# A change to a kernel

A Trainium2 kernel in raw Bass. Each change is traced through the code before it is run; then its result is given, and at the end why.

## The inputs

From the reference program:

~~~python
D_MODEL = 1024
BATCH = 1
SEQ = 256
DEPTH = 2
GRID_W = 64
N_BRANCH = 4
BRANCH_W = 256
HEAD_DIM = 64
ATT_HEADS = 4
ATT_KV_HEADS = 2
ATT_BLOCK = 128
ROPE_THETA = 10000.0
QK_EPS = 1e-6
RW_HEADS = 4
RW_DECAY_LORA = 64
RW_A_LORA = 64
RW_G_LORA = 128
RW_GN_EPS = 64e-5
RW_SIZES = (BRANCH_W, BRANCH_W, BRANCH_W, RW_DECAY_LORA, RW_DECAY_LORA, RW_A_LORA, RW_G_LORA)
RW_COLS = sum(RW_SIZES)
S5_GROUP = 16
S5_GROUPS = BRANCH_W // S5_GROUP
S5_STATE = 64
ML_HEADS = 4
ML_CHUNK = 64
ML_CONV_W = 5
IN_SIZES = (ATT_HEADS * HEAD_DIM, ATT_KV_HEADS * HEAD_DIM, ATT_KV_HEADS * HEAD_DIM, RW_COLS, BRANCH_W,
            2 * BRANCH_W, BRANCH_W, 2 * ML_HEADS, 2 * ML_HEADS, BRANCH_W)
IN_COLS = sum(IN_SIZES)
D_FF = 2816
N_EXPERTS = 8
TOP_K = 2
D_FF_EXPERT = 3584
N_DENSE = (DEPTH + 1) // 2
N_MOE = DEPTH // 2
ALPHA = (2 * DEPTH) ** 0.25
BETA = (8 * DEPTH) ** -0.25
LN_EPS = 1e-5
kernel_name = 'hybrid_gated_parallel_encoder'
~~~

The reference program's inputs, by name, type and shape:

~~~text
x: float32 [1, 256, 1024]
w_in: float32 [2, 1024, 2896]
b_in: float32 [2, 2896]
att_gq: float32 [2, 64]
att_gk: float32 [2, 64]
rw_mix: float32 [2, 2, 1088]
rw_w0: float32 [2, 2, 256]
rw_w2: float32 [2, 2, 64, 256]
rw_a0: float32 [2, 256]
rw_a2: float32 [2, 64, 256]
rw_g2: float32 [2, 128, 256]
rw_kk: float32 [2, 256]
rw_ka: float32 [2, 256]
rw_rk: float32 [2, 4, 64]
rw_ln_g: float32 [2, 256]
rw_ln_b: float32 [2, 256]
s5_lam_re: float32 [2, 2, 16, 64]
s5_lam_im: float32 [2, 2, 16, 64]
s5_log_dt: float32 [2, 2, 16]
s5_b_re: float32 [2, 16, 64, 16]
s5_b_im: float32 [2, 16, 64, 16]
s5_c_re: float32 [2, 2, 16, 16, 64]
s5_c_im: float32 [2, 2, 16, 16, 64]
s5_d: float32 [2, 256]
s5_glu_w: float32 [2, 256, 256]
s5_glu_b: float32 [2, 256]
ml_conv_w: float32 [2, 5, 512]
ml_conv_b: float32 [2, 512]
ml_ib: float32 [2, 2, 4]
ml_fb: float32 [2, 2, 4]
w_gate: float32 [2, 4, 1024, 1024]
b_gate: float32 [2, 4, 1024]
w_branch: float32 [2, 4, 256, 1024]
w_out: float32 [2, 1024, 1024]
ln1_g: float32 [2, 1024]
ln1_b: float32 [2, 1024]
ffn_w1: float32 [1, 1024, 2816]
ffn_w3: float32 [1, 1024, 2816]
ffn_w2: float32 [1, 2816, 1024]
moe_router: float32 [1, 1024, 8]
moe_w1: float32 [1, 8, 1024, 3584]
moe_w3: float32 [1, 8, 1024, 3584]
moe_w2: float32 [1, 8, 3584, 1024]
ln2_g: float32 [2, 1024]
ln2_b: float32 [2, 1024]
~~~

## The kernel

This version passes the check below. Parts that the changes do not touch are left out, as marked.

~~~python
from contextlib import ExitStack
import numpy as np
import concourse.bass as bass
from concourse import mybir
from concourse.alu_op_type import AluOpType as ALU
F32 = mybir.dt.float32
I32 = mybir.dt.int32
U32 = mybir.dt.uint32
ACT = mybir.ActivationFunctionType
AX = mybir.AxisListType.X
P = 128
T = 256
TT = T // P
D = 1024
KT = D // P
DEPTH = 2
# ... lines 17 to 25 left out
ALPHA = (2 * DEPTH) ** 0.25
# ... lines 27 to 31 left out
RING = 4
EX_RING = 7
UNIT = 3 * KT * P
PITCH = T + 4
NTILE = 23
(U0, Q0, K0, V0, R0, RK0, RV0, WD, GL, AIF, MQ0, MV0, MO0) = (0, 2, 4, 5, 6, 8, 10, 12, 13, 14, 15, 19, 21)
# ... lines 38 to 43 stand in the diff
BRANCHES = [br for br, k in MERGE_UNITS if k == 4]
EX_STEPS = DFE // P
STRIP = 64
# ... lines 47 to 49 left out
PV = {}
# ... lines 51 to 55 left out
PM = {}
for _name, _n in [("a2", W), ("g2", W), ("w2", W), ("bre", 2 * P), ("bim", 2 * P), ("cre", 512), ("cim", 512),
                  ("glu", 2 * W), ("router", KT * NE)]:
    PM[_name] = (sum(n for _, n in PM.values()), _n)
NPM = sum(n for _, n in PM.values())
CO = {}
# ... lines 62 to 68 stand in the diff
def constants():
    c = np.zeros((P, NCO), np.float32)
    def put(name, a):
        at, n = CO[name]
        c[:, at:at + n] = np.asarray(a, np.float32).reshape(P, n)
# ... lines 74 to 95 left out
    for d in range(2):
        for lev in range(6):
            s = 1 << lev
            pair = j // (2 * s) == i // (2 * s)
# ... lines 100 to 111 left out
    put("tie", np.broadcast_to([1e6] + [NE - 1 - e for e in range(1, NE)], (P, NE)))
    put("places", np.broadcast_to(np.concatenate([k * np.array(PLACES) for k in (1, 2, 3)]), (P, 3 * NE)))
    put("turn", np.broadcast_to(TURN, (P, NE)))
# ... lines 115 to 121 stand in the diff
    shape = list(a.shape)
    shape[axis] = n
    return a.to_broadcast(shape)
def encoder(nc, A):
    with ExitStack() as ctx:
# ... lines 127 to 130 left out
        banks = [ctx.enter_context(nc.psum_tensor(f"bank{i}", [P, 512], F32)) for i in range(8)]
        RB = 6
        ring = sb("ring", [P, RING, UNIT])
        x_tok = sb("x_tok", [P, TT, D])
        xT = sb("xT", [P, KT, T])
# ... lines 136 to 149 left out
        arena = sb("arena", [P, ARENA])
        def area(at, *shape):
            n = int(np.prod(shape))
            assert at + n <= ARENA, (at, shape)
            v = arena[:, at:at + n]
            if len(shape) == 1:
                return v
            names = "abcde"[:len(shape)]
            return v.rearrange(f"p ({' '.join(names)}) -> p {' '.join(names)}", **dict(zip(names, shape)))
        def C(name, k=0, n=None):
            at, m = CO[name]
            return cst[:, at + k:at + (m if n is None else k + n)]
        def V(name, k=0, n=1):
            at, _ = PV[name]
            return pv[:, at + k:at + k + n]
        def M(name, k=0, n=None):
            at, m = PM[name]
# ... lines 167 to 169 left out
        S = {n: sem(n) for n in (
# ... lines 171 to 174 left out
            "rw_sq", "rw_ss", "rw_bonus", "rw_V", "rw_cum", "rw_exp", "rw_feat", "rw_tok", "rw_M", "rw_CT", "rw_P",
            "rw_X", "rw_XT", "rw_Z", "rw_U", "rw_Y", "rw_S", "rw_yc", "rw_ysq", "rw_rs", "rw_done",
            "s5_par", "s5_mag", "s5_c", "s5_bu", "s5_rn", "s5_fr", "s5_cos", "s5_sin", "s5_prod", "s5_read", "s5_poly", "s5_th", "s5_g",
# ... lines 178 to 184 stand in the diff
            "ys_ready", "yT_turned", "ys_lo", "ys_hi",
            "z_filled", "z_init", "z_added", "selw_turned", "y_part", "xs_staged", "xg_gathered",
            "xg_moved", "part_filled")}
        slot_loaded = [sem(f"slot{i}_loaded") for i in range(RING)]
        extra_loaded = [sem(f"extra{i}_loaded") for i in range(EX_RING - RING)]
        issued = {}
        def inc(ins, name):
            issued[name] = issued.get(name, 0) + 1
            return ins.then_inc(S[name], 1)
        def stepper(eng, own):
            def step(ins, name=None, hold=True):
                name = name or own
                inc(ins, name)
                if hold:
                    eng.wait_ge(S[name], issued[name])
            return step
        units = {}
        stream = []
        def slot(u):
            return ring[:, u % RING, :]
        def add_unit(key, src, shape):
            u = len(stream)
            n = int(np.prod(shape))
            names = "abc"[:len(shape)]
            dst = slot(u)[:, 0:n].rearrange(f"p ({' '.join(names)}) -> p {' '.join(names)}",
                                            **dict(zip(names, shape)))
            units[key] = u
            stream.append((key, src, dst))
        first_ff = {}
        for L in range(DEPTH):
            for k, (j, n) in enumerate(IN_UNITS):
                add_unit(("in", L, k), A["w_in"][L, j:j + n].rearrange("n p c -> p n c"), (n, D))
            for br, k in MERGE_UNITS:
# ... lines 218 to 220 left out
                else:
                    add_unit(("branch", L, br), A["w_branch"][L, br], (2, D))
            for k in range(4):
                add_unit(("out", L, k), A["w_out"][L, k], (2, D))
# ... lines 225 to 231 stand in the diff
            u = units[key]
            pe.wait_ge(slot_loaded[u % RING], 16 * slot_uses(u))
            return stream[u][2]
        jobs, job_at = [], {}
        unfilled, filled_at = [], {}
        unit_end = {}
        used_before = {}
# ... lines 239 to 295 left out
        def sums_done(L, br, k):
            return 16 * L + 4 * BRANCHES.index(br) + k + 1
        extra = [area(UNIT * k, UNIT) for k in range(EX_RING - RING)]
# ... lines 299 to 304 stand in the diff
        sel, selw, selwT = area(15396, TT, CAP), area(18640, TT, P), area(15780, T)
        ro = area(16036, 40, 16)
        logitsT = area(16800, T)
        CAPP = 96
        yT = area(17100, 2, KT, CAPP)
# ... lines 310 to 317 stand in the diff
            elif kt % 2 == 0 and tt:
                name, value = ("xT_ready", 4 * (call - 1) + 3) if kt < 4 else ("xT_ready_dve", 2 * (call - 1) + 1)
                eng.wait_ge(S[name], value + kt % 4 // 2)
# ... lines 321 to 328 stand in the diff
        HIDDEN_BANK, HIDDEN_LAST = (0, 1, 0, 1, 0, 1, 4), (3, 3, 2, 2, 2, 2, 7)
        ACTIVE_H = ff_h.rearrange("p a b -> p (a b)")[:, 0:EX_RING * CAP].rearrange("p (a b) -> p a b", a=EX_RING)
# ... lines 331 to 340 left out
        def _(pe):
            releases = {}
            def open_bank(name, release, count=None, bank=None):
                n = len(jobs)
                releases[release] = count or releases.get(release, 0) + 1
                if bank is None:
                    if n >= RB:
                        pe.wait_ge(S[jobs[n - RB][0]], jobs[n - RB][1])
# ... lines 349 to 360 left out
            def unit_ends(key, name):
                unit_end[units[key]] = (name, issued[name])
# ... lines 363 to 378 left out
            def project_first(tt, kts):
                w = unit_wait(pe, ("in", 1, 0))
                if tt == 0 and kts[0] == 0:
                    open_bank(("in", 1, 0), "p_ready", bank=6)
                for kt in kts:
                    wait_xT(pe, 2, tt, kt)
                    for j in range(2):
                        last = mm(banks[6][:, j * T + tt * P:j * T + (tt + 1) * P], w[:, j, kt * P:(kt + 1) * P],
                                  xT[:, kt, tt * P:(tt + 1) * P], start=(tt == kt == j == 0), stop=(kt == KT - 1),
                                  skip_group_check=True)
# ... lines 389 to 391 left out
            def hidden_first(tt, kts):
                u0 = first_ff[0]
                for i in range(2):
                    if tt == 0 and kts[0] == 0:
                        pe.wait_ge(slot_loaded[i], 16 * slot_uses(u0 + i))
                    for g in range(2):
                        for kt in kts:
                            if i == g == 0:
                                wait_xT(pe, 1, tt, kt)
                            last = mm(banks[6 + i][:, g * T + tt * P:g * T + (tt + 1) * P],
                                      ring[:, i, (g * KT + kt) * P:(g * KT + kt + 1) * P],
# ... lines 403 to 409 stand in the diff
                for kt in kts:
                    wait_xT(pe, 3, tt, kt)
                    for c in range(0, P, STRIP):
                        o = tt * P + c
                        last = mm(banks[6][c:c + STRIP, tt * NE:(tt + 1) * NE], xT[:, kt, o:o + STRIP],
                                  M("router", kt * NE, NE), start=(tt == kt == 0), stop=(kt == KT - 1),
# ... lines 416 to 427 stand in the diff
                for k, (j0, n) in list(enumerate(IN_UNITS))[L:]:
                    if j:
                        w = unit_wait(pe, ("in", L, k))
# ... lines 431 to 433 left out
                    for i in range(n):
                        if j == 1:
                            unit_wait(pe, ("in", L, k))
# ... lines 437 to 667 left out
            def s5_read(L, n):
                d, half = n // 2, n % 2
# ... lines 670 to 672 left out
                for k in range(4):
                    for i in range(4):
                        col = (0, 1, 2, 2)[k]
                        last = mm(banks[6 + half][32 * i:32 * i + 32, 0:T],
                                  s5_cc[:, col, (d * S5T + half * 4 + i) * 32:(d * S5T + half * 4 + i + 1) * 32],
                                  s5_pr[k][:, i, :], start=(d == 0 and k == 0), stop=(d == 1 and k == 3),
                                  skip_group_check=True)
# ... lines 680 to 760 left out
            def branch(L, br, quarters, halves=(0, 1), bank=None):
                w = unit_wait(pe, ("branch", L, br))
# ... lines 763 to 780 left out
            def out_projection(L):
                b = [banks[job_at["out", L, k]] for k in range(4)]
                for u in range(4):
                    w = unit_wait(pe, ("out", L, u))
                    pe.wait_ge(S["mg_done"], 4 * L + u + 1)
# ... lines 786 to 788 left out
                    for c, k in order:
                        kt = 2 * u + c
                        last = mm(b[k][:, :], merged[:, kt, (k // 2) * P:(k // 2 + 1) * P],
                                  w[:, c, (k % 2) * 512:(k % 2 + 1) * 512], start=False, stop=(kt == KT - 1),
                                  skip_group_check=True)
                        if kt == KT - 1:
                            fill(last)
                    if u < 3:
                        inc(last, "unit_used")
                    unit_ends(("out", L, u), "unit_used" if u < 3 else "bank_filled")
# ... lines 799 to 838 stand in the diff
                z_start(range(0, 2))
                pe.wait_ge(S["ro_done"], 1)
                b = open_bank(("rank",), "dve_freed", bank=7)
# ... lines 842 to 847 left out
            def z_start(parts):
                for k in parts:
                    residual(banks[2 + k], k // 2, k % 2, False).then_inc(S["z_filled"], 1)
            def experts():
# ... lines 852 to 869 left out
                def block(it, at, n):
                    loads = pe.snap(at * 16)
                    steps = pe.snap(at * EX_RING)
                    def hidden(s):
                        sem_, before = ex_loaded[s]
                        pe.wait_ge(sem_, loads + 16 * (before + 1))
                        pe.wait_ge(S["h_ready"], steps + (h0 + s - HIDDEN_LAST[s] + 1))
                        strips(ex_slot[s], xg, banks[HIDDEN_BANK[s]], n)
                    def down(s):
                        pe.wait_ge(S["h_ready"], steps + (h0 + s + 1))
                        for dt in range(KT):
                            for c in range(0, P, STRIP):
                                o = 2 * D + dt * P + c
                                last = mm(banks[2 + dt // 4][c:c + STRIP, dt % 4 * CAP:dt % 4 * CAP + n],
                                          ex_slot[s][:, o:o + STRIP], ACTIVE_H[:, s, 0:n],
                                          start=(s == 0 and dt % 4 == 0), stop=(s == EX_RING - 1),
                                          skip_group_check=True)
                        last.then_inc(S["unit_used"], 1)
# ... lines 888 to 949 left out
            def strips(w, rhs, bank, n):
                for g in range(2):
                    for kt in range(KT):
                        for c in range(0, P, STRIP):
                            at = (g * KT + kt) * P + c
# ... lines 955 to 985 left out
        def flat(a):
            return a.rearrange("p a b -> p (a b)")
        @block.scalar
        def _(act):
# ... lines 990 to 1048 left out
            def s5_tables(L, part):
                q = lambda k: s5_q[:, k, :]
                if part == 0:
                    act.wait_ge(S["s5_par"], 3 * L + 1)
                    step(f(q(1), V("ldt", 0, 16), ACT.Exp), "s5_mag")
                if part == 1:
                    act.wait_ge(S["s5_par"], 3 * L + 2)
                    step(f(q(5), q(2), ACT.Exp), "s5_mag")
                    act.wait_ge(S["s5_par"], 3 * L + 3)
                    step(f(q(9), q(8), ACT.Sin, scale=3.14159250), "s5_mag")
                    step(f(q(11), q(8), ACT.Abs), None)
                    step(f(q(10), q(11), ACT.Sin, scale=-3.14159250, bias=HALFPI), "s5_mag")
# ... lines 1061 to 1206 left out
            def norm(k, scale):
                f(small[:, 60:61], C("ones", 0, 1), ACT.Sqrt)
                for tt in range(TT):
                    if tt and k < 3:
                        read_xT(k + 1, ((0, 0, (0, 1)),))
                    act.wait_ge(S["ln_sum"], TT * k + tt + 1)
# ... lines 1213 to 1216 left out
            def gate_hidden(s, i, n, bank, first=False, before=0):
                act.wait_ge(S["h_filled"], before + (s + 1))
                if not first:
# ... lines 1220 to 1234 stand in the diff
                for k, kt in enumerate(kts):
                    f(xg[:, kt, :], banks[bank][:, k * CAP:(k + 1) * CAP], ACT.Identity, scale=ln_cols[:, 2, 0, kt:kt + 1],
                      bias=ln_cols[:, 2, 1, kt:kt + 1]).then_inc(S["xg_ready"], 1)
# ... lines 1238 to 1244 left out
                with act.Fori(0, passes) as ps:
                    for e in range(NE):
                        it = act.snap(ps * NE + e)
                        steps = act.snap(it * EX_STEPS)
                        at = act.snap(it * BLOCKS)
                        for s in range(EX_STEPS):
                            b = s // EX_RING
                            if s % EX_RING == 0:
                                if b or e:
                                    act.wait_ge(S["xg_gathered"], at + b)
# ... lines 1255 to 1259 left out
                nc.scalar.copy(ys[0:CAP, 0:512], banks[0][0:CAP, :]).then_inc(S["ys_lo"], 1)
            act.dma_start(pv[:, :], A["pv"][0]).then_inc(S["pv_loaded"], 16)
            act.dma_start(cst[:, 0:EARLY], A["cst"][:, 0:EARLY]).then_inc(S["early_loaded"], 16)
            act.wait_ge(S["x_hi_loaded"], 16)
            act.dma_start(pm[:, :], A["pm"][0]).then_inc(S["pm_loaded"], 16)
# ... lines 1265 to 1286 left out
        def _(dve):
# ... lines 1288 to 1330 left out
            def s5_tables(L, part):
# ... lines 1332 to 1569 left out
            def s5(L):
                q = lambda k: s5_q[:, k, :]
                s5_fraction(L, 0)
                for n in range(4):
                    cos, sin = s5_cos[n % 2], s5_sin[n % 2]
                    d, half = n // 2, n % 2
# ... lines 1576 to 1621 left out
            def mlstm(L):
# ... lines 1623 to 1636 left out
                def weights(h):
                    dve.wait_ge(S["ml_E"], 4 * L + h + 1)
                    dve.wait_ge(S["ml_S"], 4 * L + h + 1)
                    pair = lambda a: a.rearrange("p a b c -> p a (b c)")
# ... lines 1641 to 1677 left out
            def products(L, br, quarters):
                for k in quarters:
                    b = bank_of(dve, ("br", L, br, k))
                    dve.wait_ge(S["mg_gate"], gates_done(L, br, k))
                    dst = flat(merged[:, 2 * k:2 * k + 2, :])
                    t = mg_t if br else mg_t0
                    step(stt(dst if br == 2 else t, gate_chunk(br, k), 1.0, b[:, :], ALU.add, ALU.mult), "mg_sum")
# ... lines 1685 to 1701 stand in the diff
                            o = slice(hf * 512, (hf + 1) * 512)
                            step(stt(x_tok[:, tt, o], sums(tt, hf), ln_mv[:, tt, 0:1], ln_gb[:, 0, o], ALU.subtract,
                                     ALU.mult), hold=hf == 1)
                    dve.wait_ge(S["ln_sd"], TT * k + tt + 1)
                    step(nc.vector.reciprocal(ln_rstd[:, tt:tt + 1], ln_rstd[:, tt:tt + 1]))
                    for hf in range(2):
                        o = slice(hf * 512, (hf + 1) * 512)
                        if k == 3:
                            step(stt(x_tok[:, tt, o], x_tok[:, tt, o], ln_rstd[:, tt:tt + 1], ln_gb[:, 1, o], ALU.mult,
                                     ALU.add), "ln_done", hold=False)
# ... lines 1712 to 1735 stand in the diff
                b = bank_of(dve, ("logits",))
                step(cp(R(1), b[:, 0:16]), "dve_freed")
                for tt in range(TT):
# ... lines 1739 to 1769 left out
            counts, key, place = ro[:, 11, 0:NE], ro[:, 28, 0:NE], ro[:, 28, NE:2 * NE]
# ... lines 1771 to 1804 left out
            def experts():
# ... lines 1806 to 1817 left out
                def expert(it, e):
                    steps = dve.snap(it * EX_STEPS)
                    at = dve.snap(it * BLOCKS)
                    y = yT[:, e % 2, :, :]
                    for s in range(EX_STEPS):
                        b, i = s // EX_RING, s % EX_RING
                        bank = banks[HIDDEN_BANK[i]]
# ... lines 1825 to 1867 left out
                for n, (bank, kts) in enumerate(FIRST_GATHERS[0:2]):
                    dve.wait_ge(S["xg_filled"], n + 1)
                    for k, kt in enumerate(kts):
                        normed(xg, kt, banks[bank][:, k * CAP:(k + 1) * CAP]).then_inc(S["xg_ready"], 1)
                dve.wait_ge(S["xg_ready"], KT)
# ... lines 1873 to 1879 left out
                with dve.Fori(0, passes) as ps:
                    for e in range(NE):
                        expert(dve.snap(ps * NE + e), e)
                    ts(rank9, rank9, PASS, None, ALU.subtract).then_inc(S["rank_moved"], 1)
# ... lines 1884 to 1887 left out
                cp(ys[0:CAP, 512:D], banks[1][0:CAP, :]).then_inc(S["ys_hi"], 1)
# ... lines 1889 to 1895 left out
            for L in range(DEPTH):
# ... lines 1897 to 1901 left out
                norm(2 * L, lambda tt, hf: bank_of(dve, ("out", L, 2 * tt + hf))[:, :], 0.5, "ln_z")
                if L == 0:
                    dve.wait_ge(S["ln_cols_loaded"], 16)
# ... lines 1905 to 1911 stand in the diff
                    router()
                    experts()
                    norm(3, final_sums, 1.0)
        @block.sync
        def _(sp):
            def load(u, end=None):
                _, src, dst = stream[u]
                if u >= RING:
                    name, value = unit_end[u - RING]
                    sp.wait_ge(S[name], value)
                sp.dma_start(dst, src).then_inc(slot_loaded[u % RING], 16)
            first = stream[0][2]
            sp.dma_start(xT[:, 0:4, :], A["xT"][:, 0:4, :]).then_inc(S["x_lo_loaded"], 16)
# ... lines 1925 to 1942 stand in the diff
                if s >= len(extra):
                    name, value = unit_end[first_ff[1] + s - len(extra) - RING]
                    sp.wait_ge(S[name], value)
                sp.dma_start(ex_slot[s], A["moe"][0, s]).then_inc(ex_loaded[s][0], 16)
            def expert_unit(steps, s, src):
                sp.wait_ge(S["unit_used"], steps + (used_before["experts"] + s - EX_RING + 1))
                sp.dma_start(ex_slot[s % EX_RING], src).then_inc(ex_loaded[s % EX_RING][0], 16)
            all_units = A["moe"].rearrange("e s p c -> (e s) p c")
            def one_pass(ps):
                for s in range(EX_RING, EX_STEPS):
                    expert_unit(ps * (NE * EX_STEPS), s, A["moe"][0, s])
                for e in range(1, NE):
                    unit = sp.value_load(ex_id[0:1, e:e + 1], min_val=0, max_val=NE - 1) * EX_STEPS
                    with sp.Fori(0, BLOCKS) as b:
                        steps = sp.snap((ps * NE + e) * EX_STEPS + b * EX_RING)
                        for i in range(EX_RING):
                            sp.wait_ge(S["unit_used"], steps + (used_before["experts"] + i - EX_RING + 1))
# ... lines 1960 to 1962 left out
            sp.wait_ge(S["passes_ready"], 1)
            sp.wait_ge(S["ids_ready"], 1)
# ... lines 1965 to 1971 left out
            for n in range(2 * TT):
                tt, o = n // 2, slice((n % 2) * 512, (n % 2 + 1) * 512)
                sp.wait_ge(S["ln_done"], n + 1)
                sp.dma_start(A["out"][tt * P:(tt + 1) * P, o], x_tok[:, tt, o]).then_inc(S["stored"], 16)
            sp.wait_ge(S["stored"], 16 * 2 * TT)
        @block.gpsimd
        def _(pool):
            nc.gpsimd.memset(proj[:, :, 0:2], 0.0)
            nc.gpsimd.memset(proj[:, :, 2 + T:PITCH], 0.0).then_inc(S["pads_zeroed"], 1)
            pool.dma_start(ln_cols[:, :, :, :], A["ln_cols"]).then_inc(S["ln_cols_loaded"], 16)
            pool.wait_ge(S["ml_done"], 1)
            pool.dma_start(pv[:, :], A["pv"][1]).then_inc(S["pv2_loaded"], 16)
            pool.dma_start(pm[:, :], A["pm"][1]).then_inc(S["pm2_loaded"], 16)
            pool.wait_ge(S["mg_done"], 4)
# ... lines 1986 to 1988 left out
            pool.dma_start(ln_gb[:, :, :], A["ln"].partition_broadcast(P)).then_inc(S["lnp_loaded"], 16)
# ... lines 1990 to 2008 left out
def tables(a):
    f = np.float32
    cols = in_columns()
    flat = cols.reshape(-1)
# ... lines 2013 to 2025 left out
    out["w_out"] = a["w_out"].reshape(DEPTH, 4, 2, P, D).transpose(0, 1, 3, 2, 4)
    def mlp(w1, w3, w2):
# ... lines 2028 to 2034 stand in the diff
                               for n in ("ln1", "ln2")]).transpose(3, 0, 1, 2)
    out["xT"] = a["x"][0].T.reshape(KT, P, T).transpose(1, 0, 2)
# ... lines 2037 to 2039 left out
    for L in range(DEPTH):
        def put(name, x, table=pv, at=PV):
            o, n = at[name]
            table[L, :, o:o + n] = x
# ... lines 2044 to 2056 left out
        for name, key in (("a0", "rw_a0"), ("kk", "rw_kk"), ("ka", "rw_ka"), ("rk", "rw_rk"), ("lng", "rw_ln_g"),
                          ("lnb", "rw_ln_b"), ("s5d", "s5_d"), ("glub", "s5_glu_b"), ("lre", "s5_lam_re"),
                          ("lim", "s5_lam_im"), ("convb", "ml_conv_b"), ("bgate", "b_gate")):
# ... lines 2060 to 2073 left out
        for name, key in (("bre", "s5_b_re"), ("bim", "s5_b_im")):
# ... lines 2075 to 2080 left out
        for name, key in (("cre", "s5_c_re"), ("cim", "s5_c_im")):
# ... lines 2082 to 2092 left out
def kernel(**inputs):
# ... lines 2094 to 2097 left out
    A, arrays = {}, {}
    for name, a in data.items():
        arrays[f"in_{name}"] = a
        A[name] = nc.dram_tensor(f"in_{name}", a.shape, mybir.dt.from_np(a.dtype), kind="ExternalInput").ap()
    A["out"] = nc.dram_tensor("out_x", (T, D), F32, kind="ExternalOutput").ap()
# ... lines 2103 to 2105 left out
~~~

## The check

Each version is built for the chip and then run in the instruction-level simulator with its race detector on. The run must end, and the outputs must be finite and agree with the reference within bounds. A version can fail by a data race, a semaphore race, a deadlock, NaN or inf, wrong values, a read of memory that it has not written, or a refusal by the build. The simulator fills memory that was never written with NaN and refuses most reads of bytes that still belong to an earlier tile. The race detector takes semaphore waits and drains, with what follows from them, as order. Queue order serves between TensorE's matmuls and transposes, except in the row-tile case below; on another engine it does not order a compute instruction's write after an earlier compute instruction's read, whatever the distance. It also counts as data races, when nothing orders them, two engines on one PSUM bank and 32-partition quadrant, reads included; two matmuls from different row tiles of one tiling mode into one bank and quadrant; and two Pool instructions in which different Q7 cores both read or both write the same 16 partitions, the cores being counted from each operand's start partition. A wait on an engine's compute instruction covers its earlier compute instructions. Most reads of SBUF or PSUM bytes last written under another tensor's name are refused, padding included.

## Change 1, to the kernel above

~~~diff
--- before.py
+++ after.py
@@ -38,6 +38,7 @@
 ROW_I, ROW_F = 64, 96
 IN_UNITS = [(0, 2)] + [(j, 3) for j in range(2, NTILE, 3)]
 FF_STEPS = DFF // P
+FF_PAIRS = FF_STEPS // 2
 MERGE_UNITS = [(2, 0), (2, 1), (2, 2), (2, 3), (2, 4), (0, 0), (0, 1), (0, 2), (0, 3), (1, 0), (1, 1), (1, 2), (1, 3),
                (0, 4), (3, 0), (1, 4), (3, 1), (3, 2), (3, 3), (3, 4)]
 GATES = [u for u in MERGE_UNITS if u[1] < 4]
@@ -62,7 +63,7 @@
 for _name, _n in [("trow", T), ("eps", 8), ("ones", P), ("ident", P), ("mean64", P), ("sum64", P), ("rot", P), ("cos", T), ("sin", T), ("cmask", 4 * CH),
                   ("lmask", 12 * CH), ("reset", T), ("win", 2 * 3 * P), ("before", P),
                   ("cap", CAP), ("eye64", CH), ("e8", NE), ("tie", NE), ("places", 3 * NE), ("skip", NE), ("turn", NE),
-                  ("resid", 2 * P)]:
+                  ("resid", 3 * P)]:
     CO[_name] = (sum(n for _, n in CO.values()), _n)
 NCO = sum(n for _, n in CO.values())
 EARLY = CO["ident"][0]
@@ -115,7 +116,7 @@
     put("skip", np.broadcast_to(PASS - np.array(PLACES), (P, NE)))
     put("e8", np.broadcast_to(np.arange(NE), (P, NE)))
     put("eps", np.broadcast_to([1e-6, 64e-5, 1e-5, np.pi / 2, 1.0, 4e-5, MAGIC, -MAGIC], (P, 8)))
-    put("resid", np.concatenate([ALPHA * np.eye(P), 2 * ALPHA * np.eye(P)], 1))
+    put("resid", np.concatenate([ALPHA * np.eye(P), 2 * ALPHA * np.eye(P), -ALPHA * np.eye(P)], 1))
     return c
 def bc(ap, axis, n):
     a = ap.unsqueeze(axis)
@@ -178,7 +179,8 @@
             "s5_glu", "s5_done",
             "ml_conv", "ml_tanh", "ml_qk", "ml_f", "ml_ln", "ml_rows", "ml_col", "ml_v", "ml_S", "ml_D", "ml_E",
             "ml_W", "ml_em", "ml_h", "ml_done", "ml_o", "ml_stored", "ml_G",
-            "mg_gate", "mg_sum", "mg_done", "ln_sum", "ln_sd", "ln_z", "ln_z2", "ln_done", "dn_half", "h_filled", "h_silu",
+            "x_sums", "up_first", "up_copied", "dn_copied", "up_sums", "up_freed", "gate_summed", "dn_sums", "dn_part",
+            "mg_gate", "mg_sum", "mg_done", "ln_sum", "ln_sd", "ln_z", "ln_z2", "ln_done", "h_filled", "h_silu",
             "h_ready", "y_lo", "y_hi",
             "ro_done", "ro_diff", "ro_exp", "sel_ready", "xg_filled", "xg_ready", "sc_filled",
             "wT_ready", "passes_ready", "ids_ready", "rank_moved",
@@ -225,7 +227,9 @@
             first_ff[L] = len(stream)
             if L == 0:
                 for s in range(FF_STEPS):
-                    add_unit(("ff", s), A["ffn"][s].unsqueeze(1), (1, UNIT))
+                    add_unit(("ff", s), A["ffn_up"][s].unsqueeze(1), (1, 2 * D))
+                for p in range(FF_PAIRS):
+                    add_unit(("down", p), A["ffn_down"][p], (2, D))
         def slot_uses(u):
             return u // RING + 1
         def unit_wait(pe, key):
@@ -299,6 +303,12 @@
         ln_gb = area(9216, 2, D)
         ln_bs, ln_mv, ln_rstd = area(11264, TT, 2, 6), area(11288, TT, 2), area(11292, TT)
         ff_sl, ff_h = area(11300, 2, T), area(11812, 4, T)
+        up_sum = [area(9216, 4, 512), area(12836, 4, 512)]
+        x_sum, h_all = area(7168, 4, 4, P), area(1536, FF_STEPS, T)
+        h_sum = area(0, 2, 4, P)
+        up_mix = area(14884, 8, P)
+        dn_sum = area(7168, 4, 512)
+        dn_mix = [area(12836 + 512 * k, 512) for k in range(4)]
         xg, xg_next = area(12836, KT, CAP), area(13604, KT, CAP)
         ys_part, x_cols = area(14372, 2 * P), area(14628, TT, 2 * P)
         ys = area(12836, D)
@@ -310,8 +320,8 @@
         z_sum = xT.rearrange("p k t -> p (k t)").rearrange("p (a d) -> p a d", a=TT)
         nine = [area(16676 + 20 * k, TT, NE + 2) for k in range(3)]
         rank9, choice9, weight9 = (a[:, :, 0:NE + 1] for a in nine)
-        def resid(doubled):
-            return C("resid", P * doubled, P)
+        def resid(kind):
+            return C("resid", P * kind, P)
         def wait_xT(eng, call, tt, kt):
             if kt % 4 == 0 and not tt:
                 eng.wait_ge(S["xT_ready"], 4 * (call - 1) + kt // 4 + 1)
@@ -321,8 +331,12 @@
         FILL_GATES = {0: (0, 3), 1: (1, 0), 2: (1, 1), 3: (1, 2), 4: (1, 3)}
         ROWS_LEVEL, TOKENS_LEVEL = 3, (1, 2)
         S5_BU_AT, S5_READ_AT, S5_ANGLE_AT = 1, {6: 0, 8: 1, 10: 2}, {1: 0, 3: 1, 5: 2, 7: 3}
-        S5_TABLES_AT, S5_WEIGHTS_AT = (4, 7, 12), 16
+        S5_TABLES_AT, S5_WEIGHTS_AT = (0, 2, 4), 6
         BRANCH_DONE = [("at_done", 4), ("rw_done", 1), ("s5_done", 1), ("ml_done", 1)]
+        UP_BANKS = ((0, 1, 4), (2, 3, 5))
+        DOWN_BANK = {"P1": 0, "P2": 4, "P3": 6, "P4": 5, "P5": 7, "P6": 1, "P7": 2}
+        DOWN_FIRST = ("P1", "P2", "P4", "P5", "P6", "P3", "P7")
+        DOWN_LAST = ("P1", "P2", "P6", "P5", "P3", "P7", "P4")
         FINAL_BANK = (4, 5, 7, 3)
         FIRST_GATHERS = ((0, (0, 1, 2, 3)), (1, (4, 5)), (7, (6, 7)))
         BLOCKS = EX_STEPS // EX_RING
@@ -403,7 +417,8 @@
                                       xT[:, kt, tt * P:(tt + 1) * P], start=(tt == kt == g == 0), stop=(kt == KT - 1),
                                       skip_group_check=True)
                     if tt:
-                        last.then_inc(S["h_filled"], 1)
+                        inc(last, "h_filled")
+                        unit_ends(("ff", i), "h_filled")
             def route_first(tt, kts):
                 if tt == 0 and kts[0] == 0:
                     open_bank(("logits",), "dve_freed", bank=6)
@@ -416,12 +431,12 @@
                                   skip_group_check=True)
                 if tt:
                     fill(last, ("logits",))
-            def residual(bank, tt, hf, doubled):
+            def residual(bank, tt, hf, kind, first=True):
                 for q in range(4):
                     for c in range(0, P, STRIP):
                         o = tt * P + c
-                        last = mm(bank[c:c + STRIP, q * P:(q + 1) * P], xT[:, 4 * hf + q, o:o + STRIP], resid(doubled),
-                                  start=(q == 0), stop=False, skip_group_check=True)
+                        last = mm(bank[c:c + STRIP, q * P:(q + 1) * P], xT[:, 4 * hf + q, o:o + STRIP], resid(kind),
+                                  start=(first and q == 0), stop=False, skip_group_check=True)
                 return last
             def project(L):
                 j = 2 * L
@@ -799,40 +814,68 @@
             def all_banks_free():
                 for n in range(max(0, len(jobs) - RB), len(jobs)):
                     pe.wait_ge(S[jobs[n][0]], jobs[n][1])
-            def h_products(w, bank):
-                for g in range(2):
-                    for kt in range(KT):
-                        last = mm(bank[:, g * T:(g + 1) * T], w[:, (g * KT + kt) * P:(g * KT + kt + 1) * P],
-                                  xT[:, kt, :], start=(kt == 0), stop=(kt == KT - 1))
-                last.then_inc(S["h_filled"], 1)
+            def hidden(n):
+                w = unit_wait(pe, ("ff", n))[:, 0, :]
+                a, b, first = (banks[k] for k in UP_BANKS[n % 2])
+                if n >= 4:
+                    pe.wait_ge(S["up_freed"], n - 3)
+                def product(out, left, right):
+                    for k in range(4):
+                        last = mm(out, left[:, k * P:(k + 1) * P], right[:, k, :], start=(k == 0), stop=(k == 3))
+                    return last
+                quarter = lambda g, half: w[:, (2 * g + half) * 512:(2 * g + half + 1) * 512]
+                x = lambda half, tt: xT[:, 4 * half:4 * half + 4, tt * P:(tt + 1) * P]
+                at = lambda bank, k: bank[:, k * P:(k + 1) * P]
+                sums = up_sum[n % 2]
+                inc(product(at(first, 0), quarter(0, 0), x(0, 0)), "up_first")
+                product(at(a, 0), quarter(0, 1), x(1, 0))
+                pe.wait_ge(S["x_sums"], 1)
+                product(at(b, 0), quarter(1, 1), x_sum[:, 3])
+                pe.wait_ge(S["up_sums"], n - 1)
+                product(at(b, 1), sums[:, 0], x_sum[:, 0])
+                product(at(a, 1), sums[:, 1], x_sum[:, 1])
+                product(at(b, 2), sums[:, 2], x_sum[:, 2])
+                inc(product(at(a, 2), sums[:, 3], x(1, 1)), "h_filled")
+                unit_ends(("ff", n), "h_filled")
+            def down(p):
+                w = unit_wait(pe, ("down", p))
+                h = lambda odd, tt: h_all[:, 2 * p + odd, tt * P:(tt + 1) * P]
+                half = lambda odd, hf: w[:, odd, hf * 512:(hf + 1) * 512]
+                sums, w_sums = h_sum[:, p % 2], up_sum[p % 2]
+                sides = {"P1": (h(0, 0), half(0, 0)), "P2": (h(1, 0), half(1, 0)), "P3": (sums[:, 3], half(1, 1)),
+                         "P4": (h(1, 1), w_sums[:, 3]), "P5": (sums[:, 0], w_sums[:, 0]),
+                         "P6": (sums[:, 1], w_sums[:, 1]), "P7": (sums[:, 2], w_sums[:, 2])}
+                end = p == FF_PAIRS - 1
+                if p == 0:
+                    pe.wait_ge(S["up_freed"], FF_STEPS - 3)
+                for k, name in enumerate(DOWN_LAST if end else DOWN_FIRST):
+                    if k == 2:
+                        pe.wait_ge(S["dn_sums"], p + 1)
+                    if p == 0 and name == "P7":
+                        pe.wait_ge(S["up_freed"], FF_STEPS - 2)
+                    left, right = sides[name]
+                    last = mm(banks[DOWN_BANK[name]][:, :], left, right,
+                              start=(p == 0 and name in ("P1", "P6", "P7")), stop=end, skip_group_check=True)
+                    if end:
+                        inc(last, "dn_part")
+                if not end:
+                    inc(last, "unit_used")
+                unit_ends(("down", p), "dn_part" if end else "unit_used")
             def dense():
-                assert (FF_STEPS - 2) % 4 == 0 and len(jobs) % RB == 0
-                u0 = first_ff[0]
-                assert u0 % RING == 0 and FF_STEPS % 4 == 2
-                used_before["dense"] = issued["unit_used"]
-                def hidden(s, i):
-                    pe.wait_ge(slot_loaded[i], 16 * (u0 // RING + 1) + (s - i) * 4)
-                    pe.wait_ge(S["h_ready"], s - 1)
-                    h_products(ring[:, i, :], banks[6 + i % 2])
-                def down(s, i, last_step=False):
-                    pe.wait_ge(S["h_ready"], s + 1)
-                    for k in range(4):
-                        last = mm(banks[2 + k][:, :], ff_h[:, i, (k // 2) * P:(k // 2 + 1) * P],
-                                  ring[:, i, 2 * D + (k % 2) * 512:2 * D + (k % 2 + 1) * 512],
-                                  start=False, stop=last_step, skip_group_check=True)
-                        if last_step and k == 1:
-                            last.then_inc(S["dn_half"], 1)
-                    last.then_inc(S["unit_used"], 1)
+                assert len(jobs) % RB == 0 and first_ff[0] % RING == 0
                 all_banks_free()
-                for k in range(4):
-                    residual(banks[2 + k], k // 2, k % 2, False)
-                down(0, 0)
-                with pe.Fori(0, FF_STEPS - 2, 4) as s:
-                    for i in range(4):
-                        hidden(s + i + 2, (i + 2) % 4)
-                        down(s + i + 1, (i + 1) % 4)
-                down(FF_STEPS - 1, (FF_STEPS - 1) % 4, True)
-                issued["unit_used"] += FF_STEPS
+                for n in range(2, FF_STEPS):
+                    hidden(n)
+                    if n == 3:
+                        pe.wait_ge(S["h_ready"], 2)
+                        residual(banks[DOWN_BANK["P3"]], 0, 1, 0)
+                        residual(banks[DOWN_BANK["P3"]], 1, 1, 2, first=False)
+                        residual(banks[DOWN_BANK["P5"]], 1, 1, 0)
+                pe.wait_ge(S["up_copied"], FF_STEPS - 2)
+                residual(banks[DOWN_BANK["P2"]], 0, 0, 0)
+                residual(banks[DOWN_BANK["P4"]], 1, 0, 0)
+                for p in range(FF_PAIRS):
+                    down(p)
             def router():
                 assert len(jobs) % RB == 0
                 all_banks_free()
@@ -1220,15 +1263,20 @@
                     act.wait_ge(S["h_ready"], before + (s - 1))
                 f(ff_sl[:, i % 2, 0:n], bank[:, 0:n], ACT.Silu).then_inc(S["h_silu"], 1)
             def dense():
-                for s in range(2):
-                    gate_hidden(s, s, T, banks[6 + s], first=True)
-                for s in range(2, FF_STEPS):
-                    gate_hidden(s, s, T, banks[6 + s % 2])
-                    if s == S5_TABLES_AT[0]:
-                        act.wait_ge(S["pv2_loaded"], 16)
-                        s5_tables(1, 0)
-                    if s == S5_TABLES_AT[1]:
-                        s5_tables(1, 1)
+                for n in range(2):
+                    gate_hidden(n, n, T, banks[6 + n], first=True)
+                for n in range(2, FF_STEPS):
+                    act.wait_ge(S["up_first"], n - 1)
+                    act.wait_ge(S["up_freed"], n - 2)
+                    step(nc.scalar.copy(up_mix[:, 7, :], banks[UP_BANKS[n % 2][2]][:, 0:P]), "up_copied", hold=False)
+                    act.wait_ge(S["gate_summed"], n - 1)
+                    act.wait_ge(S["h_ready"], n - 1)
+                    f(ff_sl[:, n % 2, :], flat(up_mix[:, 0:2, :]), ACT.Silu).then_inc(S["h_silu"], 1)
+                act.wait_ge(S["pv2_loaded"], 16)
+                s5_tables(1, 0)
+                s5_tables(1, 1)
+                act.wait_ge(S["dn_part"], 1)
+                step(nc.scalar.copy(dn_mix[3], banks[DOWN_BANK["P1"]][:, :]), "dn_copied", hold=False)
             def experts():
                 act.wait_ge(S["xg_filled"], 3)
                 bank, kts = FIRST_GATHERS[2]
@@ -1685,17 +1733,40 @@
                     if br != 2:
                         step(tt_(dst, dst, t, ALU.add), "mg_done" if br == NBR - 1 else None)
             def dense_sums(tt, hf):
-                if tt:
-                    dve.wait_ge(S["unit_used"], used_before["dense"] + FF_STEPS)
-                return banks[2 + 2 * tt + hf][:, :]
+                return dn_sum[:, 2 * tt + hf, :]
+            def down_mix(k):
+                P_ = lambda name: banks[DOWN_BANK[name]][:, :]
+                u2, u3, u4, p1 = dn_mix
+                c = lambda n: dn_sum[:, n, :]
+                if k == 0:
+                    dve.wait_ge(S["dn_copied"], 1)
+                    dve.wait_ge(S["dn_part"], 2)
+                    step(tt_(c(0), p1, P_("P2"), ALU.add), hold=False)
+                    dve.wait_ge(S["dn_part"], 3)
+                    step(tt_(u2, p1, P_("P6"), ALU.add))
+                if k == 1:
+                    dve.wait_ge(S["dn_part"], 4)
+                    step(tt_(u4, u2, P_("P5"), ALU.add))
+                    dve.wait_ge(S["dn_part"], 5)
+                    step(tt_(c(1), u4, P_("P3"), ALU.add))
+                if k == 2:
+                    dve.wait_ge(S["dn_part"], 6)
+                    step(tt_(u3, u2, P_("P7"), ALU.add))
+                    dve.wait_ge(S["dn_part"], 7)
+                    step(tt_(c(2), u3, P_("P4"), ALU.add), hold=False)
+                    step(tt_(c(3), u3, P_("P5"), ALU.add))
             def final_sums(tt, hf):
                 dve.wait_ge(S["sc_filled"], tt + 1)
                 return banks[FINAL_BANK[2 * tt + hf]][:, :]
             def norm(k, sums, scale, name=None):
                 for tt in range(TT):
                     for hf in range(2):
+                        if k == 1 and tt == 0:
+                            down_mix(hf)
                         step(nc.vector.bn_stats(ln_bs[:, tt, hf, :], sums(tt, hf)), hold=hf == 1)
                     step(nc.vector.bn_aggr(ln_mv[:, tt, :], flat(ln_bs[:, tt, :, :])), "ln_sum")
+                    if k == 1 and tt == 0:
+                        down_mix(2)
                     if k == 3:
                         dve.wait_ge(S["lnp_loaded"], 16)
                         for hf in range(2):
@@ -1712,24 +1783,85 @@
                         else:
                             step(ts(x_tok[:, tt, o], sums(tt, hf), ln_mv[:, tt, 0:1], ln_rstd[:, tt:tt + 1], ALU.subtract,
                                     ALU.mult), name, hold=False)
-            def gate_hidden(s, i, n, bank, before=None):
-                dve.wait_ge(S["h_silu"], s + 1)
-                if before is not None:
-                    dve.wait_ge(S["unit_used"], s - 3 + before)
-                tt_(ff_h[:, i, 0:n], ff_sl[:, i % 2, 0:n], bank[:, n:2 * n], ALU.mult).then_inc(S["h_ready"], 1)
+            def x_sums():
+                b11, b12, b21, b22 = (xT[:, 4 * half:4 * half + 4, tt * P:(tt + 1) * P] for half in range(2)
+                                      for tt in range(2))
+                t = lambda k: x_sum[:, k]
+                dve.wait_ge(S["xT_ready"], 4)
+                dve.wait_ge(S["xT_ready_dve"], 2)
+                step(tt_(t(2), b22, b12, ALU.subtract), hold=False)
+                step(tt_(t(0), b12, b11, ALU.subtract))
+                step(tt_(t(1), b22, t(0), ALU.subtract))
+                step(tt_(t(3), b21, t(1), ALU.subtract), "x_sums", hold=False)
+            def loaded(key):
+                u = units[key]
+                dve.wait_ge(slot_loaded[u % RING], 16 * slot_uses(u))
+                return stream[u][2]
+            def up_sums(n):
+                w = loaded(("ff", n))[:, 0, :]
+                a11, a12, a21, a22 = (w[:, 512 * k:512 * (k + 1)] for k in range(4))
+                s_ = lambda k: up_sum[n % 2][:, k]
+                step(tt_(s_(2), a11, a21, ALU.subtract), hold=False)
+                step(tt_(s_(0), a21, a22, ALU.add))
+                step(tt_(s_(1), s_(0), a11, ALU.subtract))
+                step(tt_(s_(3), a12, s_(1), ALU.subtract), "up_sums", hold=False)
+            def down_sums(p):
+                w = loaded(("down", p))
+                b11, b12, b21, b22 = (w[:, odd, hf * 512:(hf + 1) * 512] for odd in range(2) for hf in range(2))
+                t = lambda k: up_sum[p % 2][:, k]
+                a11, a21, a12, a22 = (h_all[:, 2 * p + odd, tt * P:(tt + 1) * P] for odd in range(2) for tt in range(2))
+                s_ = lambda k: h_sum[:, p % 2, k]
+                step(tt_(t(2), b22, b12, ALU.subtract), hold=False)
+                step(tt_(s_(2), a11, a21, ALU.subtract), hold=False)
+                step(tt_(s_(0), a21, a22, ALU.add), hold=False)
+                step(tt_(t(0), b12, b11, ALU.subtract))
+                step(tt_(s_(1), s_(0), a11, ALU.subtract), hold=False)
+                step(tt_(t(1), b22, t(0), ALU.subtract))
+                step(tt_(s_(3), a12, s_(1), ALU.subtract), hold=False)
+                step(tt_(t(3), b21, t(1), ALU.subtract), "dn_sums", hold=False)
+            def up_mixed(n):
+                dve.wait_ge(S["h_filled"], n + 1)
+                a, b, _ = (banks[k] for k in UP_BANKS[n % 2])
+                part = lambda bank, k, m=1: bank[:, k * P:(k + m) * P]
+                pair = lambda bank, k: part(bank, k, 2).rearrange("p (a t) -> p a t", a=2)
+                dve.wait_ge(S["up_copied"], n - 1)
+                step(tt_(up_mix[:, 0:3:2, :], bc(up_mix[:, 7, :], 1, 2), pair(a, 0), ALU.add))
+                step(tt_(up_mix[:, 3:5, :], bc(up_mix[:, 2, :], 1, 2), pair(b, 1), ALU.add))
+                step(tt_(up_mix[:, 1, :], up_mix[:, 3, :], part(a, 2), ALU.add), "gate_summed", hold=False)
+                step(tt_(up_mix[:, 5:7, :], bc(up_mix[:, 4, :], 1, 2), pair(b, 0), ALU.add), "up_freed", hold=False)
             def dense():
-                for s in range(4):
-                    gate_hidden(s, s, T, banks[6 + s % 2])
-                for s in range(4, FF_STEPS):
-                    gate_hidden(s, s % 4, T, banks[6 + s % 2], used_before["dense"])
-                    if s == S5_TABLES_AT[0]:
+                x_sums()
+                for n in range(2, 4):
+                    up_sums(n)
+                for n in range(2):
+                    dve.wait_ge(S["h_silu"], n + 1)
+                    tt_(h_all[:, n, :], ff_sl[:, n % 2, :], banks[6 + n][:, T:2 * T], ALU.mult).then_inc(S["h_ready"], 1)
+                for n in range(2, FF_STEPS):
+                    up_mixed(n)
+                    if n + 2 < FF_STEPS:
+                        up_sums(n + 2)
+                    else:
+                        dve.wait_ge(S["h_ready"], 2 * (n + 3 - FF_STEPS))
+                        down_sums(n + 2 - FF_STEPS)
+                    dve.wait_ge(S["up_freed"], n - 1)
+                    dve.wait_ge(S["h_silu"], n + 1)
+                    tt_(h_all[:, n, :], ff_sl[:, n % 2, :], flat(up_mix[:, 5:7, :]), ALU.mult).then_inc(S["h_ready"], 1)
+                dve.wait_ge(S["h_ready"], FF_STEPS)
+                for p in range(FF_PAIRS):
+                    if p + 2 < FF_PAIRS:
+                        dve.wait_ge(*down_done(p))
+                        down_sums(p + 2)
+                    if p == S5_TABLES_AT[0]:
                         dve.wait_ge(S["pv2_loaded"], 16)
                         params(1)
-                    if s in S5_TABLES_AT:
-                        s5_tables(1, S5_TABLES_AT.index(s))
-                    if s == S5_WEIGHTS_AT:
+                    if p in S5_TABLES_AT:
+                        s5_tables(1, S5_TABLES_AT.index(p))
+                    if p == S5_WEIGHTS_AT:
                         dve.wait_ge(S["pm2_loaded"], 16)
                         output_weights(1)
+            def down_done(p):
+                name, value = unit_end[units["down", p]]
+                return S[name], value
             def router():
                 R = lambda k: ro[:, k, :]
                 w2_ = lambda a: a.rearrange("p (t e) -> p t e", t=2)
@@ -1905,7 +2037,6 @@
                 read_xT(2 * L + 1)
                 if L == 0:
                     dense()
-                    dve.wait_ge(S["dn_half"], 1)
                     norm(1, dense_sums, 1.0, "ln_z2")
                     read_xT(2)
                 else:
@@ -1925,18 +2056,7 @@
             sp.dma_start(first[:, 0, :], A["w_in"][0, 0]).then_inc(S["w0_loaded"], 16)
             sp.dma_start(xT[:, 4:KT, :], A["xT"][:, 4:KT, :]).then_inc(S["x_hi_loaded"], 16)
             sp.dma_start(first[:, 1, :], A["w_in"][0, 1]).then_inc(slot_loaded[0], 16)
-            u0, u1 = first_ff[0], first_ff[0] + FF_STEPS
-            for s in range(FF_STEPS):
-                unit_end[u0 + s] = ("unit_used", used_before["dense"] + s + 1)
-            for u in range(1, u0 + 4):
-                load(u)
-            fours = A["ffn"][4:4 * (FF_STEPS // 4)].rearrange("(q i) p c -> q i p c", i=4)
-            with sp.Fori(0, FF_STEPS // 4 - 1) as q:
-                for i in range(4):
-                    sp.wait_ge(S["unit_used"], used_before["dense"] + 4 * q + i + 1)
-                    sp.dma_start(ring[:, i, :], fours[bass.ds(q, 1), i].rearrange("o p c -> p (o c)"))\
-                        .then_inc(slot_loaded[i], 16)
-            for u in range(u0 + 4 * (FF_STEPS // 4), first_ff[1]):
+            for u in range(1, first_ff[1]):
                 load(u)
             sp.wait_ge(S["ml_done"], DEPTH)
             for s in range(EX_RING):
@@ -2028,7 +2148,9 @@
         n = w1.shape[-1] // P
         up = [w.reshape(KT, P, n, P).transpose(2, 1, 0, 3).reshape(n, P, D) for w in (w1, w3)]
         return np.concatenate(up + [w2.reshape(n, P, D)], 2)
-    out["ffn"] = mlp(a["ffn_w1"][0], a["ffn_w3"][0], a["ffn_w2"][0])
+    ffn = mlp(a["ffn_w1"][0], a["ffn_w3"][0], a["ffn_w2"][0])
+    out["ffn_up"] = ffn[:, :, 0:2 * D]
+    out["ffn_down"] = ffn[:, :, 2 * D:].reshape(FF_PAIRS, 2, P, D).transpose(0, 2, 1, 3)
     out["moe"] = np.stack([mlp(a["moe_w1"][0, e], a["moe_w3"][0, e], a["moe_w2"][0, e]) for e in range(NE)])
     out["ln"] = np.stack([a["ln2_g"][-1], a["ln2_b"][-1]])
     out["ln_cols"] = np.stack([np.stack([a[n + x][L].reshape(KT, P) for x in ("_g", "_b")]) for L in range(DEPTH)
~~~

### Trace

1. Hunks in order.
   - `FF_PAIRS` = 22 // 2 = 11. `resid` grows from 2P to 3P and gains -ALPHA·I.
   - Nine semaphores are added and `dn_half` is removed.
   - The dense stream is 22 `("ff", s)` units of 2048 and 11 `("down", p)` units of (2, 1024).
   - New arena views: `h_sum` 0..1024, `h_all` 1536..7168, `x_sum` and `dn_sum` 7168..9216, `up_sum` 9216..11264 and 12836..14884, `dn_mix` 12836..14884, `up_mix` 14884..15908.
   - `S5_*_AT` and the bank maps change. `hidden_first` counts through `inc`. `residual` takes `kind` and `first`.
   - PE, ACT and DVE get a new `dense`. DVE also gets `down_mix` and a changed `norm`. SP loads every dense unit with `load`. `tables` splits `ffn`.

2. Is the up algebra right? In `up_sums`, s0=a21+a22, s1=s0-a11, s2=a11-a21, s3=a12-s1. In `x_sums`, t0=b12-b11, t1=b22-t0, t2=b22-b12, t3=b21-t1. The products are: `first`=a11b11 (P1); bank a = a12b21 (P2), s1t1 (P6), s3b22 (P3); bank b = a22t3 (P4), s0t0 (P5), s2t2 (P7). `up_mixed` writes slots 0 and 2 as P1+(P2,P6), and slots 3 and 4 as slot 2+(P5,P7). Slot 1 is slot 3+P3, and slots 5 and 6 are slot 4+(P4,P5). That gives c11, c12, c21 and c22 with the sign of P4 already turned. Silu takes slots 0:2, and the product takes 5:7. Correct.

3. Is the down algebra right? `h(odd, tt)` gives a11, a21, a12, a22 in the unpacking order odd, then tt. The sides match the same scheme. c0=P1+P2, c1=P1+P6+P5+P3, c2=P1+P6+P7+P4, c3=P1+P6+P7+P5. The residual of (1,1) is seeded in P5, so it also enters c1. Bank 6 is seeded with R(0,1) and then `kind` 2 of (1,1), which cancels it. P2 carries R(0,0) and P4 carries R(1,0). Correct.

4. Accumulation bits. By the Trainium skill's PSUM page, a start clears bits over the whole bank and the written quadrants. In `hidden`, regions sharing a bank run one after another, each finished before the next start. In `residual`, only q=0 starts in each 64-row strip, later q overwrite cleared bits, and `first=False` adds. Banks 4, 5, 6 and 7 are never restarted by `down`; banks 0, 1 and 2 start at p=0. Closed.

5. Up banks. n=2 uses 0,1,4, n=3 uses 2,3,5, and n=4 waits `up_freed` 1, which is n=2's. At n=21 the wait is 18, n=19's. `up_mixed(n)` waits `up_copied` n-1, so the ACT read of `first` precedes `up_freed`. Banks 6 and 7 are seeded at n=3 after `h_ready` 2, the multiplies that read them. Banks 4 and 5 are seeded after `up_copied` 20, n=21's copy. `down(0)` waits `up_freed` 19 (n=20, banks 0,1), and P7 waits 20 (n=21, bank 2). Closed.

6. `up_mix` reuse. Could ACT overwrite slot 7 early? At n=3 it waits `up_freed` 1. Could DVE overwrite slots 0:2 under Silu? It waits `h_silu` n+1 before `up_mixed(n+1)`. Slot 3 is read by the unheld `gate_summed` instruction, but `dve.wait_ge(S["up_freed"], n - 1)` follows. Slots 5:7 are read by the multiply, and the next held step, a later DVE instruction, covers it before they are rewritten. `ff_sl` is guarded by `h_ready` n-1. Closed.

7. Sums against ring slots and PE. PE waits `up_sums` n-1 (n=2 gives 1, n=21 gives 20) before its last products, so `h_filled` implies DVE has also left the slot. `load` of u+4 waits that. `up_sums(n+2)` rewrites `up_sum[n%2]` after `h_filled` n+1. `down_sums(0)` and `(1)` follow `up_mixed(20)` and `(21)`. For p=0, 5 and 8, `down_sums(p+2)` waits `down_done(p)`, and PE waits `dn_sums` p+1 before use. Within the sums, each dependent read follows a held step. DVE waits `slot_loaded` at full multiples of 16, and no following load into that slot can start before its read. Closed.

8. `h_all` on PE. P1 and P2 run before the `dn_sums` wait at each p. At p=0, `h_ready` 2 covers units 0 and 1. At p=1 and 2, `up_freed` 20 is a later DVE instruction than the writes up to n=20. At p=10, unit 21 is needed; PE has passed `dn_sums` 10, issued after DVE's `h_ready` 22 wait. Closed.

9. Can the engines block each other? Unit down 0 is u0+22 and needs `h_filled` for unit 18; down 1 needs unit 19. Both precede `down_sums(0)` at n=20. During `down`, DVE waits on PE only for PE's p, whose sums are already made. ACT's table parts wait on `s5_par`, which DVE issues at p=0 and 2; PE itself does not wait on ACT there. No cycle in the printed lines.

10. The end. DOWN_LAST is P1,P2,P6,P5,P3,P7,P4, and `down_mix` waits 2,3,4,5,6,7 for P2,P6,P5,P3,P7,P4. ACT copies bank 0 after `dn_part` 1. The copy lands on `up_sum[1]`, last read at p=9, earlier on PE; p=10 uses `up_sum[0]`. `dn_sum` replaces `x_sum`, finished before `down`. c(0) is unheld, but the held u2 step covers it before `bn_stats`; c(3) covers c(2). Each VectorE add has one PSUM input. All bank reads finish before `ln_z2`, so the transposes and bank 6's `project_first` come later.

11. Counts. `h_filled` = 2+20 = 22, with `h_silu` and `h_ready` also 22, as the experts' offset had before. This takes `hidden_first` to count once per unit, as ACT's waits already demand. `unit_used` gains 10 instead of 22, but is tracked through `issued`. `unit_end` exists for each ff and down unit, the last one `dn_part` 7. `first_ff[1]` moves from 86 to 97 if each unit adds one entry, so expert slots shift modulo 4. The lines defining `ex_slot` and `ex_loaded` are left out; the printed `unit_end[first_ff[1] + s - len(extra) - RING]` follows the shift.

12. Arena overlap. `extra` at 0..9216 is filled only after `ml_done` 2. `ln_gb` shares 9216..11264 with `up_sum[0]`; its DMA comes after `mg_done` 4 and lines that are left out, so its time relative to dense is not shown. The places of the layer 1 S5 tables are left out too. Neither gives a printed fault.

13. Host layout. `ffn_down` is (11, P, 2, D), matching `(2, D)`; `ffn_up[s]` is (P, 2D), matching `(1, 2 * D)`. `resid(2)` lies inside 3P. Growth in `cst` is 512 bytes per partition.

14. Weighing. No printed line yields a fault. The riskiest new access is DVE's rewrite of `up_sum` while PE may read it, closed by `dve.wait_ge(S["h_filled"], n + 1)` and later `down_done(p)`. What remains is the unseen arena neighbours and the expert slot mapping. The forecast is that it passes.

Verdict before the run: it passes the check (chance of passing: 77 in 100).

### Result

The version passed the check. It also gave the right result on a Trainium2 chip.

## Why change 1 passed

A near version failed with a data race:

~~~text
RaceCondition: Single-core race (core 0)
WRITE(arena) without proper synchronization with prior op READ(arena) which is PE instruction #2187, but this WRITE is only synchronized with PE instructions through #2181.
Prior Instruction I-2655 :  PE Matmult out=[dt.float32@bank5_set:[[512, 128], [1, 512]]] in=[dt.float32@arena_set+10752:[[19328, 128], [1, 512]], dt.float32@arena_set+7040:[[19328, 128], [1, 128]]] start_tensor_calc=False stop_tensor_calc=True tile_size=(128, 128) tile_position=(0, 0)  update:S[dn_part]++1
[cut]
~~~

From that version to this one:

~~~diff
--- before.py
+++ after.py
@@ -309,5 +309,5 @@
         up_mix = area(14884, 8, P)
         dn_sum = area(7168, 4, 512)
-        dn_mix = [area(9216 + 512 * k, 512) for k in range(4)]
+        dn_mix = [area(12836 + 512 * k, 512) for k in range(4)]
         xg, xg_next = area(12836, KT, CAP), area(13604, KT, CAP)
         ys_part, x_cols = area(14372, 2 * P), area(14628, TT, 2 * P)
~~~

The place most easily broken is the scratch for the last sums, because ACT starts writing it while six of the seven last products are still to come. `act.wait_ge(S["dn_part"], 1)` orders the copy into `dn_mix[3]` only after P1 at p=10. P5, P6, P7 and P4 still read `up_sum[0]` after that, since 10 % 2 is 0.

`dn_mix = [area(12836 + 512 * k, 512) for k in range(4)]` lays the scratch exactly over `up_sum[1]`. PE last reads that at p=9, before P1 of p=10, and a wait on an engine's compute instruction covers its earlier compute instructions.

The near version had `area(9216 + 512 * k, 512)`, which is `up_sum[0]`, with `dn_mix[3]` at 10752. The message names a PE read at arena 10752 and 7040 into bank5. That is P4 at p=10: `w_sums[:, 3]`, and `h(1, 1)` at 1536 + 21·256 + 128. The write was ordered only through #2181. Seven products make #2181 P1 and #2187 P4, so the writer is likely the ACT copy; the message does not name it.

The deciding rule, from the check: a write must be ordered, by semaphore waits and drains and what follows from them, after every earlier read of the same bytes by another engine.

The trace in hindsight. The forecast was right. Step 10 decided it: the copy "lands on `up_sum[1]`, last read at p=9", while "p=10 uses `up_sum[0]`". That is the very difference from the near version. Step 14 named DVE's rewrite of `up_sum`, by `up_sums` and `down_sums`, as the riskiest access, closed by its waits; the near version's fault lay in the neighbouring reuse that step 10 had closed.

Steps 9, 11 and 12 rested partly on left-out lines: the `s5_par` increments, `ex_slot` and `ex_loaded`, and the time of the `ln_gb` load and the place of the layer 1 tables. The simulator pass settles these for the check, and the chip run gave the right result.

To carry over. When scratch is laid over a double-buffered operand while the last trip is still running, work out which half that trip reads from its parity, and compare it with the exact product that the writer's wait covers.
